# A change to a kernel

A Trainium2 kernel in raw Bass. Each change is traced through the code before it is run; then its result is given, and at the end why.

## The inputs

From the reference program:

~~~python
D_MODEL = 1024
BATCH = 1
SEQ = 128
DEPTH = 1
DEC_BATCH = 1
DEC_SEQ = 512
PAST_LEN = 128
GRID_W = 64
RET_HEADS = 4
RET_DK = 128
RET_DV = 256
RET_CHUNK = 128
HG_HEADS = 8
HG_DK = 128
HG_DV = 128
HG_CHUNK = 32
D_FF = 2816
N_MOD = 9
ROPE_BASE = 10000.0
EPS = 1e-6
RET_QK = RET_HEADS * RET_DK
RET_V = RET_HEADS * RET_DV
HG_KW = HG_HEADS * HG_DK
HG_VW = HG_HEADS * HG_DV
SPLITS = (RET_QK, RET_QK, RET_V, RET_V, HG_KW, HG_KW, HG_KW, HG_VW, HG_VW, D_MODEL, D_MODEL)
IN_WIDTH = sum(SPLITS)
kernel_name = 'hybrid_retention_hgrn2_diffusion_step'
_drawn_inputs = setup_inputs
def setup_inputs(seed: int = 0) -> dict:
    key = jax.random.key(seed)
    ks = jax.random.split(key, 24)
    f32 = jnp.float32
    def nrm(k, shape, scale):
        return jax.random.normal(k, shape, f32) * scale
    ret_base = jnp.asarray(np.log(2.0 ** (5.0 + np.arange(RET_HEADS)) - 1.0), f32)
    return {
        'x_prompt': nrm(ks[0], (BATCH, SEQ, D_MODEL), 1.0),
        'x_sample': nrm(ks[1], (DEC_BATCH, DEC_SEQ, D_MODEL), 1.0),
        'state_ret': nrm(ks[2], (DEC_BATCH, DEPTH, 2, RET_HEADS, RET_DK, RET_DV), 0.5),
        'state_hgrn': nrm(ks[3], (DEC_BATCH, DEPTH, 2, HG_HEADS, HG_DK, HG_DV), 0.5),
        'c': nrm(ks[4], (DEC_BATCH, D_MODEL), 1.0),
        'c_ctx': nrm(ks[5], (D_MODEL,), 1.0),
        'ada_w': nrm(ks[6], (DEPTH, D_MODEL, N_MOD * D_MODEL), 0.5 * D_MODEL ** -0.5),
        'ada_b': nrm(ks[7], (DEPTH, N_MOD * D_MODEL), 0.01),
        'norm_w': 1.0 + nrm(ks[8], (DEPTH, 3, D_MODEL), 0.01),
        'ffn1_w13': nrm(ks[9], (DEPTH, D_MODEL, 2 * D_FF), D_MODEL ** -0.5),
        'ffn1_w2': nrm(ks[10], (DEPTH, D_FF, D_MODEL), D_FF ** -0.5),
        'ffn2_w13': nrm(ks[11], (DEPTH, D_MODEL, 2 * D_FF), D_MODEL ** -0.5),
        'ffn2_w2': nrm(ks[12], (DEPTH, D_FF, D_MODEL), D_FF ** -0.5),
        'w_in': nrm(ks[13], (DEPTH, D_MODEL, IN_WIDTH), D_MODEL ** -0.5),
        'ret_decay': ret_base[None, None, :] + nrm(ks[14], (DEPTH, 2, RET_HEADS), 0.1),
        'hg_lb_logits': nrm(ks[15], (2, DEPTH + 1, HG_KW), 0.1),
        'hg_norm_w': 1.0 + nrm(ks[16], (DEPTH, HG_VW), 0.01),
        'w_ret_proj': nrm(ks[17], (DEPTH, RET_V, D_MODEL), RET_V ** -0.5),
        'w_hg_proj': nrm(ks[18], (DEPTH, HG_VW, D_MODEL), HG_VW ** -0.5),
        'w_o': nrm(ks[19], (DEPTH, D_MODEL, D_MODEL), D_MODEL ** -0.5),
        'final_norm_w': 1.0 + nrm(ks[20], (D_MODEL,), 0.01),
    }
def setup_inputs(seed=0):
    import zlib
    import numpy as np
    out = dict(_drawn_inputs(seed))
    spreads = {}
    factors = {'state_ret': 25.176,
     'state_hgrn': 31.125,
     'norm_w': 5.296,
     'hg_norm_w': 48.202,
     'final_norm_w': 34.274}
    for name, (base, spread) in spreads.items():
        noise = np.random.default_rng([zlib.crc32(name.encode()), seed]).standard_normal(out[name].shape)
        drawn = base * np.exp(spread * noise) if base else spread * noise
        out[name] = __import__('jax').numpy.asarray(drawn.astype(out[name].dtype))
    for name, factor in factors.items():
        out[name] = (out[name] * factor).astype(out[name].dtype)
    return out
~~~

## The kernel

This version passes the check below. Parts that the changes do not touch are left out, as marked.

~~~python
from contextlib import ExitStack
import numpy as np
import concourse.bass as bass
from concourse import mybir
F32 = mybir.dt.float32
F32R = mybir.dt.float32r
U32 = mybir.dt.uint32
ALU = mybir.AluOpType
ACT = mybir.ActivationFunctionType
P = 128
D_MODEL = 1024
KT = D_MODEL // P
CTX, LAT = 128, 512
T = CTX + LAT
NT = T // P
HT = T // 2
D_FF = 2816
RET_HEADS, RET_DK, RET_DV = 4, 128, 256
HG_HEADS, HG_DK, HG_DV = 8, 128, 128
# ... lines 20 to 26 left out
FF_CHUNKS = (6, 8, 8)
# ... lines 28 to 48 left out
class Stream:
# ... lines 50 to 60 left out
        for name, (steps, slot, _, base, _, _) in self.phase.items():
# ... lines 62 to 68 left out
    def index(self, name, p, i):
        _, slot, _, base, _, _ = self.phase[name]
        return base + i * len(slot) + p
    def after(self, name, p, i):
        return self.index(name, p, i) + 1 + CREDIT
# ... lines 74 to 92 left out
assert ADA.total + HEAD_PE == N_MOD * KT
C_NAMES = [("ada_b", 72), ("norm_w", 24), ("final_w", 8), ("hg_w", 8), ("lb", 32), ("decay", 8), ("kpos", 2)]
def shape_constants():
# ... lines 96 to 106 stand in the diff
    ang = np.concatenate([freq[:, None] * row, freq[:, None] * row, freq[:, None] * col, freq[:, None] * col])
# ... lines 108 to 113 stand in the diff
    masks = np.zeros((P, LEVELS, P), np.uint32)
    for u in range(LEVELS):
# ... lines 116 to 122 stand in the diff
    with ctx:
        def sb(name, shape, dt=F32, scope=ctx):
            return scope.enter_context(nc.sbuf_tensor(name, shape, dt))
        def sem(name):
            return ctx.enter_context(nc.semaphore(name))
        x = sb("x", [P, KT, T])
        h_hi, h_lo = sb("h_hi", [P, KT, T + 2], F32R), sb("h_lo", [P, KT, T + 2], F32R)
        w_hi = sb("w_hi", [P, SLOTS, KT * P], F32R)
        w_lo = sb("w_lo", [P, SLOTS, KT * P], F32R)
# ... lines 132 to 138 stand in the diff
        k_decay, c_decay = sb("k_decay", [P, 8]), sb("c_decay", [P, 8])
        soft = sb("soft", [P, 4, 16])
        scope = ExitStack()
        ada_pe = sb("ada_pe", [P, HEAD_PE, KT * P], F32, scope)
        scope.close()
        scope = ExitStack()
# ... lines 145 to 163 left out
        scope = ExitStack()
        q, k_f, k_b = (sb(n, [P, T], F32, scope) for n in ("hg_q", "hg_kf", "hg_kb"))
        g_f, g_b, b_f = (sb(n, [P, T], F32, scope) for n in ("hg_gf", "hg_gb", "hg_bf"))
        p_b = sb("hg_pb", [P, NT, P + 1], F32, scope)
        out_gate, out_sig = sb("hg_outgate", [P, T], F32, scope), sb("hg_outsig", [P, T], F32, scope)
        o_sq, o_rstd, o_gated = (sb(n, [P, T], F32, scope) for n in ("hg_osquare", "hg_orstd", "hg_ogated"))
# ... lines 170 to 176 left out
        s_fin, s_dec = sb("hg_sfin", [P, 2, P], F32, scope), sb("hg_sdec", [P, 2, NT], F32, scope)
        scope.close()
        o_ret = sb("o_ret", [P, KT, T], F32, mixer)
        scope = ExitStack()
        r_pre = pre
        r_rot = sb("ret_rot", [P, 2, T], F32, scope)
        r_tmp = sb("ret_tmp", [P, 2, T], F32, scope)
# ... lines 184 to 186 left out
        cos, sin = sb("cos", [P, T], F32, scope), sb("sin", [P, T], F32, scope)
        d_mat = sb("ret_d", [P, RET_HEADS, P], F32, scope)
        q_rows = sb("ret_qrows", [P, 8, P], F32, scope)
        r_ktok = sb("ret_ktok", [P, 2, 4, P], F32, scope)
# ... lines 191 to 196 stand in the diff
        hg_lo = sb("hg_lo", [P, KT, T], F32R, scope)
        sig_buf, hg_hi_a = sb("sig_buf", [P, 4, T], F32, scope), sb("hg_hi_a", [P, 2, T], F32R, scope)
# ... lines 199 to 204 left out
        dist = o_ret[:, 6, 0:P]
        upper, lower = o_ret[:, 6, P:2 * P], o_ret[:, 6, 2 * P:3 * P]
# ... lines 207 to 209 left out
        acc = [ctx.enter_context(nc.psum_tensor(f"acc{g}", [P, 2, 512], F32)) for g in range(2)]
        mix = [ctx.enter_context(nc.psum_tensor(f"mix{g}", [P, 2, 512], F32)) for g in range(2)]
        acc_v = [a[:, :, 0:HT] for a in acc]
        mix_v = [m[:, :, 0:HT] for m in mix]
        mix_r = [m[:].rearrange("p b n -> p (b n)") for m in mix]
        def halves(ap):
            return ap.rearrange("p (b n) -> p b n", b=2)
        loaded = [sem(f"slab_loaded{s}") for s in range(SLOTS)]
        hi_done, split_done, slab_done = sem("hi_done"), sem("split_done"), sem("slab_done")
        evacuated = [sem(f"acc_evacuated{g}") for g in range(2)]
        mixed = [sem(f"mix_evacuated{g}") for g in range(2)]
        in_c, in_crow, in_small, in_tab = sem("in_c"), sem("in_crow"), sem("in_small"), sem("in_tab")
        in_more = sem("in_more")
        in_x = [sem(f"in_x{n}") for n in range(2)]
        ada_pe_loaded = [sem(f"ada_pe_loaded{m}") for m in range(HEAD_PE)]
        ada_pe_done, silu_col_done = sem("ada_pe_done"), sem("silu_col_done")
        ones_set, silu_done = sem("ones_set"), sem("silu_done")
        ada_loaded = [sem(f"ada_loaded{s}") for s in range(ADA_SLOTS)]
        ada_read, ada_moved = sem("ada_read"), sem("ada_moved")
        small_done, small_act = sem("small_done"), sem("small_act")
        coef_done, head_coef = sem("coef_done"), sem("head_coef")
        half_done, half_evac = sem("half_slab_done"), sem("half_evacuated")
        zhi_done, zlo_done, z_pad, z_used = sem("zhi_done"), sem("zlo_done"), sem("z_pad"), sem("z_used")
        z_out, z_full = sem("z_out"), sem("z_full")
        sq_done, sq_summed, rstd_done, log_done = sem("sq_done"), sem("sq_summed"), sem("rstd_done"), sem("log_done")
        xn_done, hhi_done, hlo_done = sem("xn_done"), sem("hhi_done"), sem("hlo_done")
        uhi_done, ulo_done = sem("uhi_done"), sem("ulo_done")
        y_out, states_out = sem("y_out"), sem("states_out")
        pool_waited, dve_waited = sem("pool_waited"), sem("dve_waited")
        def load_slab(sp, name, p, i):
            slot = ST.phase[name][1][p]
            sp.wait_ge(split_done, ST.slot_clear(name, p, i))
            sp.dma_start(raw[:, slot, :], d["w"][ST.index(name, p, i)]).then_inc(loaded[slot], 16)
# ... lines 243 to 271 left out
        def project(pe, name, p, i, src_hi, src_lo, k_tiles=KT, ks=None, tiles_done=None):
            ks = ks or range(k_tiles)
            if ks[0] == 0:
                pe.wait_ge(split_done, ST.after(name, p, i))
# ... lines 276 to 280 left out
        def project_scaled(pe, name, n, use):
            z_hi, z_lo = Z_TILES[n]
            for p in range(Z_SLABS[n]):
                s, g = ST.phase[name][1][p], ST.phase[name][2][p]
                pe.wait_ge(split_done, ST.after(name, p, 0))
# ... lines 286 to 302 left out
        def tail_halves(pe, name, n, src_hi, src_lo, k_tiles, use):
            i = KT // 4 - 1
            for p in (2, 3):
                pe.wait_ge(split_done, ST.after(name, p, i))
# ... lines 307 to 313 left out
                        norm_pe(pe, n, 0, use)
        def projected(eng, name, p, i):
# ... lines 316 to 322 stand in the diff
            hg = [norm2[0], norm2[1] + 1]
            ret = [hg[0] + HG0 * HG_HEADS, hg[1] + HG1 * HG_HEADS]
            norm3 = [ret[0] + RT0 * RET_HEADS, ret[1] + RT1 * RET_HEADS]
            norm4 = [norm3[0], norm3[1] + 1]
        def mix_free(pe, g, n):
            pe.wait_ge(mixed[g], n)
        def load_ada(sp, m, slot):
            sp.wait_ge(ada_read, m + (1 if slot == 3 else 2))
            sp.dma_start(ada_raw[:, slot, :], d["ada"][m]).then_inc(ada_loaded[slot], 16)
        def load_ada_step(sp, name, i):
            per = dict((n, p) for n, _, p in ADA_PLAN)[name]
            m = ADA.first[name] + i * per
            for s in range(per):
                load_ada(sp, m + s, s)
# ... lines 337 to 340 left out
        head_mod = mix[0][:, 0, 0:4 * KT].rearrange("p (a k e) -> p a k e", a=2, e=2)
# ... lines 342 to 349 left out
        def head_coefs(dve):
            dve.wait_ge(ada_pe_done, KT)
            bias = small["ada_b"][:].rearrange("p (a k) -> p a k", k=KT)[:, 0:2, :].unsqueeze(3).to_broadcast([P, 2, KT, 2])
            dve.tensor_tensor(mod[:, 0:2, :, :], head_mod, bias, ALU.add).then_inc(mixed[0], 1)
            dve.wait_ge(mixed[0], Uses.norm2[0])
# ... lines 355 to 371 left out
        sq_added = sem("sq_added")
# ... lines 373 to 389 left out
        def square_act(act, n, k, b=None):
# ... lines 391 to 400 left out
            dst = sq_sum if k < 2 else square
            act.activation(dst[:, k % 2, span(b)], x[:, k, span(b)], ACT.Square).then_inc(sq_done, 1)
# ... lines 403 to 429 left out
        def norm_newton_dve(dve, n, b, use):
# ... lines 431 to 433 left out
            dve.scalar_tensor_tensor(out=shaped(log_ms, b), in0=mean_square(b), scalar=D_MODEL * EPS, in1=shaped(rstd, b),
                                     op0=ALU.add, op1=ALU.mult).then_inc(mixed[1], 1)
            dve.wait_ge(mixed[1], use + (b or 0) + 1)
# ... lines 437 to 467 left out
        def residual_tile(dve, name, i, p, part, b=None, n=0):
# ... lines 469 to 474 left out
            for lo, hi, e in {None: ((0, CTX, 0), (CTX, HT, 1), (HT, T, 1))}.get(b) or segments(b):
                src = acc[g][:, lo // HT, lo % HT:lo % HT + hi - lo]
# ... lines 477 to 494 left out
        def scaled_out_dve(dve, n, p, dst):
# ... lines 496 to 499 left out
            dve.tensor_tensor(halves(dst), acc_v[g], halves(rstd[:]), ALU.mult).then_inc(evacuated[g], 1)
# ... lines 501 to 566 left out
        def scaled_up_dve(dve, j):
            base = u_base(2, 0)
# ... lines 569 to 674 left out
        def head_pe(pe):
# ... lines 676 to 680 left out
            for p in range(2):
                pe.wait_ge(split_done, ST.after("up10", p, 0))
# ... lines 683 to 687 left out
        def up_act(act, f, c):
            name = f"up{f}{c}"
            act.preload_act_table_set("silu_and_others")
            with act.Fori(1 if name == "up20" else 0, FF_CHUNKS[c] // 2) as i:
                for half in range(2):
# ... lines 693 to 695 left out
                    act.activation(halves(gate_a[:]), acc_v[0], ACT.Silu).then_inc(evacuated[0], 1)
                    acc_read(act, name, pb, i)
                    act.activation(u_hi[:, j, 0:T], u_full[:], ACT.Copy).then_inc(uhi_done, 1)
        def up_dve(dve, f, c, base):
            name = f"up{f}{c}"
            with dve.Fori(1 if name == "up20" else 0, FF_CHUNKS[c] // 2) as i:
                for half in range(2):
# ... lines 703 to 705 left out
                    dve.wait_ge(ulo_done, base + j + 1)
                    dve.tensor_tensor(halves(u_full[:]), halves(gate_a[:]), acc_v[1], ALU.mult).then_inc(evacuated[1], 1)
                    dve.wait_ge(uhi_done, base + j + 1)
# ... lines 709 to 792 left out
        hg_sig, hg_gate, hg_key, hg_query, hg_og = (sem("hg_" + n) for n in ("sig", "gate", "key", "query", "og"))
        hg_ln, hg_scan, hg_arg, hg_exp, hg_qk = (sem("hg_" + n) for n in ("ln", "scan", "arg", "exp", "qk"))
        hg_lev, hg_ktok, hg_kv, hg_state = (sem("hg_" + n) for n in ("lev", "ktok", "kv", "state"))
        hg_o, hg_osq, hg_ss, hg_rstd, hg_out = (sem("hg_" + n) for n in ("o", "osq", "ss", "rstd", "out"))
        hg_vt, hg_sin_ld, hg_dec, hg_fin = (sem("hg_" + n) for n in ("vt", "sin", "dec", "fin"))
        hg_keyed = sem("hg_keyed")
# ... lines 799 to 804 left out
        def hg_evac(act, h, p):
# ... lines 806 to 812 left out
                act.wait_ge(hg_query, h)
            if again and p == O_:
# ... lines 815 to 821 stand in the diff
                act.wait_ge(z_out, Z_SLABS[1])
            for n, (src, dst, sc) in enumerate(((F_, g_f, 1.0), (B_, g_b, 1.0), (F_, k_f, -1.0), (B_, k_b, -1.0),
                                                (Q_, q, 1.0), (O_, out_sig, 1.0))):
                if again and n == 0:
                    act.wait_ge(hg_scan, 2 * h)
                if again and n == 2:
                    act.wait_ge(hg_arg, N_ARG * h)
                if again and n == 4:
                    act.wait_ge(hg_qk, N_QK * h)
                if again and n == 5:
                    act.wait_ge(hg_og, h)
                acc_read(act, "hg", src, h)
                act.activation(dst[:], pre[:, src, :], ACT.Sigmoid, scale=sc).then_inc(hg_sig, 1)
# ... lines 835 to 845 stand in the diff
        def hg_act(act, m, h, next_evac, slabs):
            split_hi_act(act, *slabs[0])
# ... lines 848 to 850 left out
            act.activation(v_tok[:].rearrange("p c t -> p (c t)"), mix_r[0][:, 0:T], ACT.Copy).then_inc(mixed[0], 1)
            for u in range(LEVELS):
# ... lines 853 to 855 left out
                if u in (1, 3, 5):
                    next_evac((1, 3, 5).index(u))
# ... lines 858 to 869 left out
            next_evac(3)
            for n in range(2):
                act.wait_ge(hg_ktok, 2 * m + n + 1)
                act.activation(k_tok[:, n].rearrange("p c t -> p (c t)"), mix_r[n][:, 0:4 * P],
# ... lines 874 to 890 stand in the diff
            act.activation(o_rstd[:], o_sq[:], ACT.Exp, scale=-0.5).then_inc(hg_rstd, 1)
        def hg_arguments(dve, m, u):
# ... lines 893 to 934 left out
        def hg_score_read(dve, m, u):
            dve.wait_ge(hg_lev, (LEVELS + 1) * m + u + 1)
            flat = att[:].rearrange("p c t -> p (c t)")
            if u == 0:
                dve.tensor_copy(flat, mix_r[0][:, 0:T]).then_inc(mixed[0], 1)
            else:
                g, before = (u - 1) % 2, (u - 1) // 2
                dve.wait_ge(mixed[g], (Uses.hg[0] + HG0 * m + 2 if g == 0 else Uses.hg[1] + HG1 * m + 1) + before)
                mask = masks[:, u - 1, :].unsqueeze(1).to_broadcast([P, NT, P])
                dve.sem_inc(dve_waited, 1)
                dve.copy_predicated(att[:], mask, tiles5(mix_r[u % 2][:, 0:T])).then_inc(mixed[u % 2], 1)
# ... lines 946 to 973 left out
        def hg_dve(dve, m, h, slabs):
# ... lines 975 to 990 left out
            dve.wait_ge(states_out, 16 * (m + 1))
            dve.tensor_copy(s_fin[:, 0, :], mix[0][:, 1, 0:P])
            dve.tensor_copy(s_fin[:, 1, :], mix[1][:, 1, 0:P]).then_inc(hg_fin, 1)
# ... lines 994 to 1005 left out
            dve.wait_ge(hg_o, m + 1)
            dve.wait_ge(hg_osq, m + 1)
            dve.wait_ge(hg_og, m + 1)
            dve.wait_ge(hg_out, m + 1)
            dve.scalar_tensor_tensor(out=o_gated[:], in0=mix_r[0][:, 0:T], scalar=small["hg_w"][:, bass.ds(m, 1)],
                                     in1=out_gate[:], op0=ALU.mult, op1=ALU.mult).then_inc(mixed[0], 1)
            dve.wait_ge(mixed[0], Uses.hg[0] + HG0 * (m + 1))
# ... lines 1013 to 1047 left out
        def hg_out_pe(pe, m):
            pe.wait_ge(hg_state, 6 * m + 6)
            pe.wait_ge(mixed[1], Uses.hg[1] + HG1 * m + 4)
# ... lines 1051 to 1058 left out
            last.then_inc(hg_o, 1)
        def hg_ss_pe(pe, m):
            pe.wait_ge(hg_osq, m + 1)
# ... lines 1062 to 1094 left out
            next_head(4, range(6, 8))
            hg_ss_pe(pe, m)
        part_hi, part_lo = sem("part_hi"), sem("part_lo")
# ... lines 1098 to 1104 stand in the diff
        tab_in, masks_in = sem("tab_in"), sem("masks_in")
        def ret_tables_load(act):
            act.wait_ge(hg_out, HG_HEADS + 1)
            act.wait_ge(states_out, 16 * (HG_HEADS + 1))
            for n, (dst, src) in enumerate(((cos[:], d["cos"]), (sin[:], d["sin"]), (dist, d["dist"]), (upper, d["upper"]),
                                            (lower, d["lower"]), (rows, d["rows"].rearrange("p (d t) -> p d t", d=2)))):
                act.dma_start(dst, src).then_inc(tab_in, 16)
        def ret_tables_act(act):
            act.wait_ge(tab_in, 16 * 6)
            for n in range(RET_HEADS):
# ... lines 1115 to 1117 left out
                act.activation(e_mat[n][:, 0, :], dist, ACT.Exp, scale=log_gam[:, n:n + 1])
                act.activation(e_mat[n][:, 1, :], dist, ACT.Exp, scale=log_gam[:, RET_HEADS + n:RET_HEADS + n + 1]).then_inc(rt_exp, 1)
        def ret_tables_dve(dve):
            for n in range(RET_HEADS):
                dve.wait_ge(rt_exp, n + 1)
                dve.tensor_tensor(e_mat[n][:, 0, :], e_mat[n][:, 0, :], upper, ALU.mult)
                dve.tensor_tensor(e_mat[n][:, 1, :], e_mat[n][:, 1, :], lower, ALU.mult).then_inc(rt_tmp, 1)
            for n in range(RET_HEADS):
                dve.wait_ge(rt_tmp, 2 + n + 1)
                dve.tensor_tensor(d_mat[:, n, :], e_mat[n][:, 0, :], e_mat[n][:, 1, :], ALU.add).then_inc(rt_dmat, 1)
        def ret_evac(act, h, p):
            projected(act, "ret", p, h)
# ... lines 1130 to 1134 left out
            if first and p in (K_, Q2_, V0_, V1_):
                pass
            elif p in (K_, Q2_):
                act.wait_ge(rt_kq, 2 * h)
            elif p in (V0_, V1_):
                act.wait_ge(rt_vt, 2 * h)
            else:
                act.wait_ge(rt_out, 2 * h + 1)
# ... lines 1143 to 1148 stand in the diff
                act.wait_ge(rt_vt, 2 * m + e + 1)
                act.activation(r_v[:, :, e, :], tiles5(mix_r[e][:, 0:T]), ACT.Copy).then_inc(mixed[e], 1)
            act.dma_start(r_sin[:], d["s_ret"][m]).then_inc(rt_sin_ld, 16)
# ... lines 1152 to 1155 left out
        def gate_evac(act, p, n, odd):
# ... lines 1157 to 1159 left out
            act.activation(halves(sig_buf[:, 2 * odd + p, :]), acc_v[p], ACT.Sigmoid).then_inc(evacuated[p], 1)
        def ret_act(act, m, h):
# ... lines 1162 to 1174 stand in the diff
                    act.activation(hg_hi[k], o_hg[:, k, :], ACT.Copy).then_inc(part_hi, 1)
            act.wait_ge(rt_fin, m + 1)
            act.dma_start(d["out_ret"][m], r_sfin[:]).then_inc(states_out, 16)
            if h is None:
                gate_evac(act, 0, 1, 1)
            act.preload_act_table_set("natural_log_exp_and_others")
            for e in range(2):
                act.wait_ge(rt_o, 2 * m + e + 1)
                act.activation(r_tmp[:, e, :], mix_r[e][:, 0:T], ACT.Square).then_inc(rt_osq, 1)
            if h is not None:
                ret_evac(act, h, V1_)
            act.wait_ge(rt_ss, m + 1)
            act.activation(halves(r_tmp[:, 0, :]), mix_v[0], ACT.Ln, bias=eps[:, 0:1], scale=1.0 / RET_DV).then_inc(mixed[0], 1)
            act.wait_ge(mixed[0], Uses.ret[0] + RT0 * (m + 1))
            act.activation(r_tmp[:, 1, :], r_tmp[:, 0, :], ACT.Exp, scale=-0.5).then_inc(rt_rstd, 1)
            if h is None:
                act.preload_act_table_set("sigmoid_and_others")
                gate_evac(act, 1, 1, 1)
            if h is not None:
# ... lines 1194 to 1196 left out
        def part_lo_dve(dve, name, k):
            src, hi, lo, before = (o_hg, hg_hi, hg_lo, 0) if name == "hg" else (o_ret, ret_hi_tiles, ret_lo, KT)
            dve.wait_ge(part_hi, before + k + 1)
            dve.tensor_tensor(lo[:, k, :], src[:, k, :], hi[k].bitcast(F32), ALU.subtract).then_inc(part_lo, 1)
        def ret_turn_dve(dve, m):
            first = isinstance(m, int) and m == 0
            if first:
# ... lines 1204 to 1215 stand in the diff
            for w in range(2):
                row = q_rows[:, bass.ds(RET_HEADS * w + m, 1), :].to_broadcast([P, 4, P])
                dve.tensor_tensor(r_qdec[:, w, :].rearrange("p (c t) -> p c t", c=4),
                                  r_rot[:, 1, CTX:T].rearrange("p (c t) -> p c t", c=4), row, ALU.mult).then_inc(rt_qdec, 1)
            dve.wait_ge(rt_sc, m + 1)
            dve.wait_ge(rt_dmat, RET_HEADS)
            dve.tensor_tensor(r_att[:], tiles5(mix_r[0][:, 0:T]), d_mat[:, bass.ds(m, 1), :].to_broadcast([P, NT, P]),
                              ALU.mult).then_inc(mixed[0], 1)
            dve.wait_ge(rt_kt, m + 1)
            kt5 = tiles5(mix_r[1][:, 0:T])
            dve.tensor_scalar(r_ktok[:, 0], kt5[:, 0:4, :], k_decay[:, bass.ds(m, 1)], None, ALU.mult)
            dve.tensor_scalar(r_ktok[:, 1, 0, :], kt5[:, 0, :], k_decay[:, bass.ds(RET_HEADS + m, 1)], None, ALU.mult)
            dve.tensor_scalar(r_ktok[:, 1, 1:4, :], kt5[:, 2:5, :], k_decay[:, bass.ds(RET_HEADS + m, 1)], None,
                              ALU.mult).then_inc(mixed[1], 1)
            dve.wait_ge(rt_kv, 2 * m + 2)
            dve.wait_ge(states_out, 16 * (HG_HEADS + m + 1))
            dve.wait_ge(rt_sin_ld, 16 * (m + 1))
            dve.tensor_copy(r_sfin[:, 0, :], mix_r[0][:, 0:RET_DV])
            dve.tensor_copy(r_sfin[:, 1, :], mix_r[1][:, 0:RET_DV]).then_inc(rt_fin, 1)
# ... lines 1235 to 1247 left out
            for e in range(2):
                dve.wait_ge(rt_osq, 2 * m + e + 1)
                acc_read(dve, "ret", G0_ + e, m)
                dve.tensor_tensor(r_pre[:, G0_ + e, :], mix_r[e][:, 0:T], r_pre[:, G0_ + e, :], ALU.mult).then_inc(mixed[e], 1)
            dve.wait_ge(mixed[1], Uses.ret[1] + RT1 * (m + 1))
            dve.wait_ge(mixed[0], Uses.ret[0] + RT0 * (m + 1))
            dve.wait_ge(rt_rstd, m + 1)
            for e in range(2):
                dve.tensor_tensor(o_ret[:, m * 2 + e, :], r_pre[:, G0_ + e, :], r_tmp[:, 1, :], ALU.mult).then_inc(rt_out, 1)
        def ret_vt_pe(pe, m):
            for e in range(2):
                acc_read(pe, "ret", V0_ + e, m)
                mix_free(pe, e, Uses.ret[e] + (RT0, RT1)[e] * m)
# ... lines 1261 to 1281 stand in the diff
            last.then_inc(rt_kt, 1)
# ... lines 1283 to 1291 stand in the diff
                last.then_inc(rt_kv, 1)
        def ret_out_pe(pe, m):
            pe.wait_ge(rt_qdec, 2 * m + 2)
            pe.wait_ge(rt_state, 6 * m + 6)
            for e in range(2):
                dv = slice(e * P, (e + 1) * P)
                for c in range(NT):
                    cols, lat = slice(c * P, (c + 1) * P), slice((c - 1) * P, c * P)
                    last = pe.matmul(mix_r[e][:, cols], r_v[:, c, e, :], r_att[:, c, :], start=True, stop=(c == 0))
                    if c:
                        for w in range(2):
                            n = c - 1 if w == 0 else 4 - c
                            st = r_sin[:, w, dv] if n == 0 else r_srun[:, w, n - 1, dv]
                            last = pe.matmul(mix_r[e][:, cols], st, r_qdec[:, w, lat], start=False, stop=(w == 1))
# ... lines 1306 to 1312 stand in the diff
                                     start=(e == 0), stop=(e == 1))
            last.then_inc(rt_ss, 1)
        def merge_dve(dve, n, odd):
            for p in range(2):
                acc_read(dve, *gate_slab(p, n))
                projected(dve, *branch_slab(p, n))
                gated = halves(sig_buf[:, 2 * odd + p, :])
                dve.tensor_tensor(gated, gated, acc_v[p], ALU.mult).then_inc(evacuated[p], 1)
            for p in range(2):
                acc_read(dve, *branch_slab(p, n))
# ... lines 1323 to 1330 left out
        def _(sp):
            sp.dma_start(c_col[:].rearrange("p k e -> p (k e)"), d["in_ccol"]).then_inc(in_c, 16)
            def head_tile(k):
                for part in range(2):
                    m = part * KT + k
                    sp.dma_start(ada_pe[:, m, :], d["ada_pe"][m]).then_inc(ada_pe_loaded[m], 16)
            def x_part(n):
                sp.dma_start(x[:, 4 * n:4 * n + 4, :], d["x"][:, 4 * n:4 * n + 4, :]).then_inc(in_x[n], 16)
# ... lines 1339 to 1346 left out
            load_slab(sp, "up10", 0, 0)
            head_tile(6)
            load_slab(sp, "up10", 1, 0)
            head_tile(7)
            load_slab(sp, "up10", 2, 0)
            sp.dma_start(c_row[:].rearrange("p e k -> p (e k)"), d["in_c"].to_broadcast([P, 2 * D_MODEL])).then_inc(in_crow, 16)
# ... lines 1353 to 1359 stand in the diff
            load_ada_step(sp, "up10", 0)
            for f in (1, 2):
                if f == 2:
                    for name in ("hg", "ret", "gpre", "gmid", "gend", "wo"):
                        steps, slots, _, _, _, _ = ST.phase[name]
                        with sp.Fori(0, steps) as i:
                            for p in range(len(slots)):
                                load_slab(sp, name, p, i)
                for c in range(len(FF_CHUNKS)):
                    for name, steps in ((f"up{f}{c}", FF_CHUNKS[c] // 2), (f"down{f}{c}", KT // 4)):
                        with sp.Fori(1 if name == "up10" else 0, steps) as i:
                            for p in range(4):
                                load_slab(sp, name, p, i)
                            if name in ADA.first:
                                load_ada_step(sp, name, i)
            for b in range(2):
                for k in range(KT):
                    sp.wait_ge(xn_done, TILES[3, b] + k + 1)
                    sp.dma_start(d["y"][:, k, span(b)], x[:, k, span(b)]).then_inc(y_out, 16)
            sp.wait_ge(y_out, 16 * 2 * KT)
            sp.wait_ge(states_out, 16 * (HG_HEADS + RET_HEADS + 1))
        @block.gpsimd
        def _(pool):
            pool.sem_inc(split_done, CREDIT)
            for name, steps, slots, _ in PHASES:
                if name == "hg":
                    split_hg(pool)
                    pool.wait_ge(hi_done, ST.index("ret", 0, 1))
                    pool.wait_ge(split_done, ST.index("ret", 0, 1) + CREDIT)
# ... lines 1389 to 1398 left out
                else:
                    with pool.Fori(1 if name == "ret" else 0, steps) as i:
# ... lines 1401 to 1403 left out
        def _(pe):
# ... lines 1405 to 1407 left out
            pe.sem_inc(mixed[0], 1)
            pe.sem_inc(mixed[1], 1)
            pe.wait_ge(ones_set, 1)
            pe.wait_ge(silu_col_done, 1)
            mix_free(pe, 0, Uses.norm1[0])
# ... lines 1413 to 1419 stand in the diff
                hg_body_pe(pe, h - 1, "hg", h)
            hg_body_pe(pe, HG_HEADS - 1, "ret", 0)
            project(pe, "ret", 5, 0, h_hi, h_lo)
# ... lines 1423 to 1429 stand in the diff
                ret_kv_pe(pe, h - 1)
                project(pe, "ret", 3, h, h_hi, h_lo)
                ret_out_pe(pe, h - 1)
                project(pe, "ret", 4, h, h_hi, h_lo)
                ret_ss_pe(pe, h - 1)
                project(pe, "ret", 5, h, h_hi, h_lo)
# ... lines 1436 to 1442 stand in the diff
            ret_kv_pe(pe, m)
            project(pe, "gpre", 2, 0, h_hi, h_lo)
# ... lines 1445 to 1466 left out
        def _(act):
            act.sem_inc(states_out, 16)
# ... lines 1469 to 1484 left out
            hg_start_act(act, 0)
            act.wait_ge(hi_done, ST.index("hg", 2, 1))
            with act.Fori(1, HG_HEADS) as h:
# ... lines 1488 to 1493 stand in the diff
            with act.Fori(1, RET_HEADS) as h:
                ret_act(act, h - 1, h)
            ret_act(act, RET_HEADS - 1, None)
            act.wait_ge(rt_out, 2 * RET_HEADS + 1)
            act.wait_ge(states_out, 16 * (HG_HEADS + RET_HEADS + 1))
# ... lines 1499 to 1514 left out
        def _(dve):
# ... lines 1516 to 1519 left out
            dve.memset(ones[:], 1.0).then_inc(ones_set, 1)
# ... lines 1521 to 1588 left out
def _down(w2, c):
    lo = sum(FF_CHUNKS[:c]) * P
    part = _tiles(w2[lo:lo + FF_CHUNKS[c] * P])
    return np.pad(part, ((0, 0), (0, 0), (0, KT * P - part.shape[2])))
def _up(w13, c):
    t = _tiles(w13)
    n = D_FF // P
    lo = sum(FF_CHUNKS[:c])
    ab = np.stack([t[lo:lo + FF_CHUNKS[c]], t[n + lo:n + lo + FF_CHUNKS[c]]], 1)
    return ab.reshape(-1, P, KT * P)
def kernel(**inputs):
# ... lines 1600 to 1606 left out
    ret = np.stack([rk, rq, rv[0::2], rv[1::2], rg[0::2], rg[1::2]], 1).reshape(-1, P, KT * P)
# ... lines 1608 to 1649 left out
    out_hg = r["out_hg_dram"].transpose(2, 0, 1, 3)[None, None]
    return (np.ascontiguousarray(y[:CTX])[None], np.ascontiguousarray(y[CTX:])[None],
            np.ascontiguousarray(out_ret), np.ascontiguousarray(out_hg))
~~~

## The check

Each version is built for the chip and then run in the instruction-level simulator with its race detector on. The run must end, and the outputs must be finite and agree with the reference within bounds. A version can fail by a data race, a semaphore race, a deadlock, NaN or inf, wrong values, a read of memory that it has not written, or a refusal by the build. The simulator fills memory that was never written with NaN and refuses most reads of bytes that still belong to an earlier tile.

## Change 1, to the kernel above

~~~diff
--- before.py
+++ after.py
@@ -96,11 +96,6 @@
     s, t = np.arange(P)[:, None], np.arange(P)[None, :]
     ident = (s == t).astype(np.float32)
     q = RET_DK // 4
-    perm = np.zeros((P, P), np.float32)
-    for base in (0, 2 * q):
-        for j in range(q):
-            perm[base + q + j, base + j] = -1.0
-            perm[base + j, base + q + j] = 1.0
     freq = np.float32(ROPE_BASE) ** (-np.arange(q, dtype=np.float32) / np.float32(q))
     n = np.arange(LAT)
     row, col = (n // GRID_W).astype(np.float32), (n % GRID_W).astype(np.float32)
@@ -108,6 +103,7 @@
     ang = ang.astype(np.float32)
     cos = np.concatenate([np.ones((P, CTX), np.float32), np.cos(ang)], 1)
     sin = np.concatenate([np.zeros((P, CTX), np.float32), np.sin(ang)], 1)
+    sin = np.where((np.arange(P) // q % 2 == 0)[:, None], -sin, sin).astype(np.float32)
     dist = np.abs(t - s).astype(np.float32)
     upper, lower = (t >= s).astype(np.float32), (t <= s).astype(np.float32)
     rows = np.stack([np.broadcast_to(t + 1, (P, P)), np.broadcast_to(P - t, (P, P))], 1).astype(np.float32)
@@ -116,7 +112,7 @@
         half = 1 << u
         masks[:, u, :] = (s // (2 * half) == t // (2 * half)) & (s // half != t // half)
     kpos = np.stack([P - 1 - np.arange(P), np.arange(P)], 1).astype(np.float32)
-    return dict(ident=ident, perm=perm, cos=cos, sin=sin, dist=dist, upper=upper, lower=lower,
+    return dict(ident=ident, cos=cos, sin=sin, dist=dist, upper=upper, lower=lower,
                 rows=rows.reshape(P, 2 * P), masks=masks.reshape(P, LEVELS * P)), kpos
 def build(nc, d):
     ctx = ExitStack()
@@ -132,7 +128,7 @@
         raw = sb("raw", [P, SLOTS, KT * P])
         small = {n: sb("in_" + n, [P, w]) for n, w in C_NAMES}
         mod = sb("mod", [P, N_MOD, KT, 2])
-        ident, perm, ones = sb("ident", [P, P]), sb("perm", [P, P]), sb("ones", [P, P])
+        ident, ones = sb("ident", [P, P]), sb("ones", [P, P])
         eps = sb("eps", [P, 1])
         lb, lb_rest = sb("lb", [P, 2 * KT]), sb("lb_rest", [P, 2 * KT])
         log_gam, gam_tmp = sb("log_gam", [P, 8]), sb("gam_tmp", [P, 5, 8])
@@ -191,6 +187,7 @@
         r_qdec = sb("ret_qdec", [P, 2, LAT], F32, scope)
         r_srun = sb("ret_srun", [P, 2, 3, RET_DV], F32, scope)
         r_sfin = sb("ret_sfin", [P, 2, RET_DV], F32, scope)
+        r_swap = sb("ret_swap", [P, 2, T], F32, scope)
         scope.close()
         mixer.close()
         scope = ExitStack()
@@ -316,7 +313,7 @@
             eng.wait_ge(slab_done, ST.after(name, p, i))
         def acc_read(eng, name, p, i):
             eng.wait_ge(evacuated[ST.phase[name][2][p]], ST.uses(name, p, i) + 1)
-        HG0, HG1, RT0, RT1 = 7, 6, 5, 4
+        HG0, HG1, RT0, RT1 = 7, 6, 4, 3
         class Uses:
             norm1 = [1, 1]
             norm2 = [norm1[0] + 1, norm1[1] + 1]
@@ -815,7 +812,7 @@
                 act.wait_ge(hg_og, h)
             g = ST.phase["hg"][2][p]
             act.activation(halves(pre[:, p, :]), acc_v[g], ACT.Copy).then_inc(evacuated[g], 1)
-        def hg_start_act(act, h, squares=None, evac=None):
+        def hg_start_act(act, h):
             act.preload_act_table_set("sigmoid_and_others")
             again = not (isinstance(h, int) and h == 0)
             if not again:
@@ -835,11 +832,9 @@
             if not again:
                 hg_evac(act, 0, V_)
             act.preload_act_table_set("natural_log_exp_and_others")
-            for n, (g, after) in enumerate(((g_f, squares), (g_b, evac))):
+            for n, g in enumerate((g_f, g_b)):
                 act.wait_ge(hg_gate, 2 * h + n + 1)
                 act.activation(g[:], g[:], ACT.Ln, bias=lb[:, bass.ds(KT * n + h, 1)]).then_inc(hg_ln, 1)
-                if after:
-                    after()
             act.wait_ge(hg_qk, N_QK * h + 1)
             for k in (k_f, k_b):
                 act.activation(k[:], k[:], ACT.Ln).then_inc(hg_ln, 1)
@@ -874,17 +869,15 @@
                                ACT.Copy).then_inc(mixed[n], 1)
             for slab in slabs[3:]:
                 split_hi_act(act, *slab)
-            def squares():
-                act.wait_ge(hg_fin, m + 1)
-                act.dma_start(d["out_hg"][m], s_fin[:]).then_inc(states_out, 16)
-                act.wait_ge(hg_o, m + 1)
-                act.activation(o_sq[:], mix_r[0][:, 0:T], ACT.Square).then_inc(hg_osq, 1)
             if h is not None:
-                hg_start_act(act, h, squares, lambda: next_evac(4))
-            else:
+                hg_start_act(act, h)
+            act.wait_ge(hg_fin, m + 1)
+            act.dma_start(d["out_hg"][m], s_fin[:]).then_inc(states_out, 16)
+            act.wait_ge(hg_o, m + 1)
+            act.activation(o_sq[:], mix_r[0][:, 0:T], ACT.Square).then_inc(hg_osq, 1)
+            next_evac(4)
+            if h is None:
                 act.preload_act_table_set("natural_log_exp_and_others")
-                squares()
-                next_evac(4)
             act.wait_ge(hg_ss, m + 1)
             act.activation(halves(o_sq[:]), mix_v[1], ACT.Ln, bias=eps[:, 0:1], scale=1.0 / HG_DV).then_inc(mixed[1], 1)
             act.wait_ge(mixed[1], Uses.hg[1] + HG1 * (m + 1))
@@ -1098,7 +1091,8 @@
         merge_done = sem("merge_done")
         ret_hi_tiles = [ret_hi[:, k, :] for k in range(KT)]
         K_, Q2_, V0_, V1_, G0_, G1_ = range(6)
-        rt_rot, rt_tmp, rt_kq, rt_sc = (sem("ret_" + n) for n in ("rot", "tmp", "kq", "scores"))
+        rt_tmp, rt_kq, rt_sc = (sem("ret_" + n) for n in ("tmp", "kq", "scores"))
+        rt_swapped = [sem(f"ret_swapped{w}") for w in range(2)]
         rt_kt, rt_kv, rt_qdec, rt_state = (sem("ret_" + n) for n in ("kt", "kv", "qdec", "state"))
         rt_o, rt_osq, rt_ss, rt_rstd, rt_out = (sem("ret_" + n) for n in ("o", "osq", "ss", "rstd", "out"))
         rt_vt, rt_sin_ld, rt_fin, rt_dmat, rt_exp = (sem("ret_" + n) for n in ("vt", "sin", "fin", "dmat", "exp"))
@@ -1143,6 +1137,12 @@
             g = ST.phase["ret"][2][p]
             func, scale = (ACT.Silu if p >= G0_ else ACT.Copy), (float(RET_DK) ** -0.5 if p == K_ else 1.0)
             act.activation(halves(r_pre[:, p, :]), acc_v[g], func, scale=scale).then_inc(evacuated[g], 1)
+        def ret_swap_act(act, m):
+            for w, p in enumerate((K_, Q2_)):
+                acc_read(act, "ret", p, m)
+                for b in range(4):
+                    lo, src = 32 * b, 32 * (b ^ 1)
+                    act.dma_start(r_swap[lo:lo + 32, w, :], r_pre[src:src + 32, p, :]).then_inc(rt_swapped[w], 16)
         def ret_v_act(act, m):
             act.wait_ge(rt_out, 2 * m + 1)
             for e in range(2):
@@ -1162,13 +1162,15 @@
             if h is not None:
                 for p in range(3):
                     ret_evac(act, h, p)
+                    if p == Q2_:
+                        ret_swap_act(act, h)
             else:
                 act.wait_ge(rt_kq, 2 * RET_HEADS)
                 gate_evac(act, 0, 0, 0)
                 for k in range(HG_EARLY):
                     if k == 2:
                         act.wait_ge(rt_qdec, 2 * RET_HEADS)
-                        act.wait_ge(mixed[0], Uses.ret[0] + RT0 * m + 3)
+                        act.wait_ge(mixed[0], Uses.ret[0] + RT0 * m + 2)
                     if k == 4:
                         gate_evac(act, 1, 0, 0)
                         act.wait_ge(rt_kv, 2 * RET_HEADS)
@@ -1204,12 +1206,11 @@
                 dve.wait_ge(tab_in, 16 * 6)
             dve.wait_ge(rt_out, 2 * m + 1)
             for w, (p, dst) in enumerate(((K_, 0), (Q2_, 1))):
-                dve.wait_ge(rt_rot, 2 * m + w + 1)
-                dve.tensor_tensor(halves(r_tmp[:, w, :]), mix_v[w], halves(sin[:]), ALU.mult).then_inc(mixed[w], 1)
                 acc_read(dve, "ret", p, m)
-                dve.tensor_tensor(r_rot[:, dst, :], r_pre[:, p, :], cos[:], ALU.mult).then_inc(rt_tmp, 1)
+                dve.tensor_tensor(r_rot[:, dst, :], r_pre[:, p, :], cos[:], ALU.mult)
+                dve.wait_ge(rt_swapped[w], 16 * 4 * (m + 1))
+                dve.tensor_tensor(r_tmp[:, w, :], r_swap[:, w, :], sin[:], ALU.mult).then_inc(rt_tmp, 1)
                 dve.wait_ge(rt_tmp, w + 1 if first else RET_HEADS + 2 * m + w + 1)
-                dve.wait_ge(mixed[w], (Uses.ret[w] + (RT0, RT1)[w] * m + 2))
                 dve.tensor_tensor(r_rot[:, dst, :], r_rot[:, dst, :], r_tmp[:, w, :], ALU.add).then_inc(rt_kq, 1)
         def ret_dve(dve, m, last):
             dve.wait_ge(rt_kq, 2 * m + 2)
@@ -1261,21 +1262,14 @@
                 for c in range(NT):
                     last = pe.transpose(mix_r[e][:, c * P:(c + 1) * P], r_pre[:, V0_ + e, c * P:(c + 1) * P], ident[:])
                 last.then_inc(rt_vt, 1)
-        def ret_rot_pe(pe, m):
-            for w, p in enumerate((K_, Q2_)):
-                acc_read(pe, "ret", p, m)
-                mix_free(pe, w, Uses.ret[w] + (RT0, RT1)[w] * m + 1)
-                for b in range(2):
-                    last = pe.matmul(mix[w][:, b, 0:HT], perm[:], r_pre[:, p, b * HT:(b + 1) * HT], start=True, stop=True)
-                last.then_inc(rt_rot, 1)
         def ret_scores_pe(pe, m):
             pe.wait_ge(rt_kq, 2 * m + 2)
-            mix_free(pe, 0, Uses.ret[0] + RT0 * m + 2)
+            mix_free(pe, 0, Uses.ret[0] + RT0 * m + 1)
             for c in range(NT):
                 cols = slice(c * P, (c + 1) * P)
                 last = pe.matmul(mix_r[0][:, cols], r_rot[:, 0, cols], r_rot[:, 1, cols], start=True, stop=True)
             last.then_inc(rt_sc, 1)
-            mix_free(pe, 1, Uses.ret[1] + RT1 * m + 2)
+            mix_free(pe, 1, Uses.ret[1] + RT1 * m + 1)
             for c in range(NT):
                 cols = slice(c * P, (c + 1) * P)
                 last = pe.transpose(mix_r[1][:, cols], r_rot[:, 0, cols], ident[:])
@@ -1283,9 +1277,9 @@
         def ret_kv_pe(pe, m):
             tiles = ((0, 1, 2, 3), (0, 2, 3, 4))
             for w in (1, 0):
-                mix_free(pe, 1, Uses.ret[1] + RT1 * m + 3)
+                mix_free(pe, 1, Uses.ret[1] + RT1 * m + 2)
                 if w == 0:
-                    mix_free(pe, 0, Uses.ret[0] + RT0 * m + 3)
+                    mix_free(pe, 0, Uses.ret[0] + RT0 * m + 2)
                 for j, c in enumerate(tiles[w]):
                     last = pe.matmul(mix_r[w][:, j * RET_DV:(j + 1) * RET_DV], r_ktok[:, w, j, :],
                                      r_v[:, c].rearrange("p e t -> p (e t)"), start=True, stop=True)
@@ -1306,7 +1300,7 @@
                 last.then_inc(rt_o, 1)
         def ret_ss_pe(pe, m):
             pe.wait_ge(rt_osq, 2 * m + 2)
-            mix_free(pe, 0, Uses.ret[0] + RT0 * m + 4)
+            mix_free(pe, 0, Uses.ret[0] + RT0 * m + 3)
             for b in range(2):
                 for e in range(2):
                     last = pe.matmul(mix[0][:, b, 0:HT], ones[:], r_tmp[:, e, b * HT:(b + 1) * HT],
@@ -1353,7 +1347,6 @@
             for n, w in C_NAMES[2:]:
                 sp.dma_start(small[n][:], d["in_" + n]).then_inc(in_more, 16)
             sp.dma_start(ident[:], d["ident"]).then_inc(in_tab, 16)
-            sp.dma_start(perm[:], d["perm"]).then_inc(in_tab, 16)
             load_slab(sp, "up10", 3, 0)
             sp.wait_ge(ada_pe_done, KT)
             sp.wait_ge(hlo_done, KT)
@@ -1413,7 +1406,7 @@
             head_pe(pe)
             for c in range(len(FF_CHUNKS)):
                 ff_pe(pe, 1, c, u_base(1, c), Uses.norm2[1])
-            pe.wait_ge(in_tab, 32)
+            pe.wait_ge(in_tab, 16)
             project_scaled(pe, "hg", 1, Uses.norm2[1])
             project(pe, "hg", 4, 0, h_hi, h_lo, tiles_done=(hlo_done, TILES[1, None]))
             with pe.Fori(1, HG_HEADS) as h:
@@ -1423,7 +1416,6 @@
             ret_vt_pe(pe, 0)
             with pe.Fori(1, RET_HEADS) as h:
                 project(pe, "ret", 0, h, h_hi, h_lo)
-                ret_rot_pe(pe, h - 1)
                 project(pe, "ret", 1, h, h_hi, h_lo)
                 ret_scores_pe(pe, h - 1)
                 project(pe, "ret", 2, h, h_hi, h_lo)
@@ -1436,7 +1428,6 @@
                 ret_vt_pe(pe, h)
             m = RET_HEADS - 1
             project(pe, "gpre", 0, 0, h_hi, h_lo)
-            ret_rot_pe(pe, m)
             project(pe, "gpre", 1, 0, h_hi, h_lo, ks=range(0, 5))
             ret_scores_pe(pe, m)
             project(pe, "gpre", 1, 0, h_hi, h_lo, ks=range(5, 8))
@@ -1488,6 +1479,7 @@
                 hg_act(act, h - 1, h, lambda p: hg_evac(act, h, p), hg_slabs(h))
             hg_act(act, HG_HEADS - 1, None, lambda p: ret_evac(act, 0, p), RET_SLABS)
             ret_tables_load(act)
+            ret_swap_act(act, 0)
             ret_evac(act, 0, 5)
             ret_v_act(act, 0)
             ret_tables_act(act)
~~~

### Trace

1. Hunks in order.
   - `perm` disappears from the host constants, SBUF and the DMA list.
   - `sin` rows get a sign by 32-partition block.
   - `r_swap` [P, 2, T] (5120 bytes per partition) joins the end of the ret scope.
   - RT0, RT1 go 5, 4 to 4, 3.
   - `hg_start_act` loses its callbacks. `hg_act` now issues the state DMA, the Square and `next_evac(4)` after it.
   - `rt_rot` goes and `rt_swapped[2]` comes.
   - `ret_swap_act` is new: eight SBUF-to-SBUF DMAs per head on the ACT queue.
   - The ret offsets on `mixed` drop by one in ACT and PE.
   - `ret_turn_dve` reads `r_swap`. `ret_rot_pe` and its calls go. `in_tab` is waited to 16.

2. Is the rotation the same function? The old matmul gives out[j] = sum over i of perm[i, j]·r[i]. With q = 32, out[base+j] = -r[base+32+j] and out[base+32+j] = r[base+j], for base 0 and 64. The new copy uses `src = 32 * (b ^ 1)`: block 0 from 32, 1 from 0, 2 from 96, 3 from 64. `np.arange(P) // q % 2 == 0` negates rows 0-31 and 64-95. Signs and sources agree. Context columns keep sin = 0 (or -0), so they pass through.

3. Who orders the DMA reads of `r_pre`? `ret_evac` writes `r_pre[:, p, :]` and increments `evacuated[g]`. The DMA follows `acc_read(act, "ret", p, m)` on that semaphore, so the write has completed, not merely been issued. For head 0 the callbacks of the last `hg_act` reach `next_evac(4)`, so slabs K_ and Q2_ are evacuated before `ret_swap_act(act, 0)`.

4. Does the completion count hold? Each w gets four DMAs of 16, so 64 per head, and DVE waits `16 * 4 * (m + 1)`: 64, 128, ..., 256. The Trainium skill's DMA page warns that two DMAs sharing a semaphore can satisfy an intermediate threshold early. Here the threshold is the full total of everything issued: head h's DMAs come after `ret_evac(h, K_)` waits `rt_kq >= 2*h`, and `rt_kq` reaches 2h only after DVE passed both swap waits of head h-1. No later head can fill an earlier count.

5. Write-after-read on `r_swap` and `r_pre`. At h = 1, `rt_kq >= 2` follows both adds of head 0. Each add waited on `rt_tmp`, incremented by the multiply that reads `r_swap`. So the overwrite is ordered after the read. K_ and Q2_ of `r_pre` are rewritten under the same wait, after the DMAs that read them finished. Heads 2 and 3 repeat this with 4 and 6.

6. In `ret_turn_dve` the multiply into `r_rot` no longer increments anything. Can the add read it early? The next DVE multiply writes `r_tmp[:, w, :]` and increments `rt_tmp`; the add waits for that. The Trainium skill calls VectorE strict FIFO, and says a next op that is not held starts early while one intervening op or a semaphore removes the stale read. Here there are both. The counts stay: head 0 gives 1 and 2, the tables bring 6, head 1 waits 4+2+1 = 7 and then 8.

7. Do `r_rot` and `r_tmp` lose a guard with `rt_rot`? DVE still waits `rt_out >= 2*m + 1`, after head m-1's final multiplies. These follow `rt_rstd`, hence `rt_ss`, the PE sums over `r_tmp`, and transitively the scores and transposes reading `r_rot`. Nothing remains in flight.

8. PSUM accounting on `mixed[0]`, per head: V copy 1, attention multiply 2, gated output 3, Ln 4. RT0 = 4 matches. Scores wait +1, kv +2, `ret_ss_pe` +3, Ln's end RT0*(m+1). On `mixed[1]`: V copy 1, `r_ktok` 2, gated output 3; RT1 = 3, with waits +1, +2 and the end. ACT's early hg wait moves from +3 to +2, still the attention multiply. At m = 3 the totals are 16 and 12 above the base, which norm3 takes from RT0 and RT1. Any offset in unprinted lines cannot be checked; all printed ones match.

9. Deadlock in the ret loop? ACT's evacuation of K_ for head h waits for turn h-1, whose swap was issued in the preceding call. Head 0's swap waits only on the ACT's own evacuations and on `ret_tables_load`, whose waits concern the finished hg phase. DVE waiting on `rt_swapped` holds PE in `ret_scores_pe`, but neither wait feeds the swap. No cycle there.

10. Memory under `r_swap`. It lies at the end of a scope overlaid on hg tiles. The first write comes after `act.wait_ge(hg_out, HG_HEADS + 1)` and the `states_out` wait, so the last hg output and state store are complete. Later tiles such as `sig_buf` and `hg_hi` are written only after `rt_kq >= 2 * RET_HEADS` on ACT, after the last `r_swap` read. Both multiply inputs, `r_swap` and `sin`, start at partition 0. The scope grows by 5120 bytes and 512 are given back; with SLOTS and several allocations unprinted, the total cannot be formed.

11. The hg reorder. Sigmoids were ahead of the Square before and still are. New constraints: the Square now also follows the waits `hg_gate` 2h+2 and `hg_qk` N_QK*h+1. Could DVE sit in `dve.wait_ge(hg_osq, m + 1)` before producing those? The old order already needed the first gate of head h before the Square, so DVE reaches head h's start before the tail. Whether the first `hg_qk` also precedes it is in left-out DVE lines. This stays the one open place.

12. PE against the reorder: `hg_out_pe` needs no Square, and `hg_ss_pe` comes after slab 4 is projected, whose accumulator was freed by earlier evacuations. In the loop the state store only moves later; DVE waits for it at the next head's `s_fin`. For the last head, `next_evac(4)` now precedes the log-table preload, and the Ln comes after that preload.

13. `in_tab`: only `ident` increments it in printed code, so 16 is the full count. No printed line names `perm` again.

14. Weighing: the rotation, counts, overwrites and PSUM offsets all close. The residual risks are a deadlock through `hg_osq` against `hg_qk`, and space. The riskiest new access is the DMA overwrite of `r_swap`, closed by `act.wait_ge(rt_kq, 2 * h)`. The forecast is a pass.

Verdict before the run: it passes the check (chance of passing: 77 in 100).

### Result

The version passed the check. It also gave the right result on a Trainium2 chip.

## Why change 1 passed

A near version failed with a semaphore race:

~~~text
SemaphoreRace: DVE (I-11709) waits for semaphore $196 ret_rot >= 64, which can be met by Activation (I-9968) (incremented it to 16), Activation (I-9969) (incremented it to 32), Activation (I-9970) (incremented it to 48), Activation (I-9971) (incremented it to 64) and also by Activation (I-9973) (incremented it to 80), Activation (I-9974) (incremented it to 96), Activation (I-9975) (incremented it to 112), Activation (I-9976) (incremented it to 128): on hardware the wait may pass after either.
~~~

From that version to this one (the hunks that bear on the fault; 5 others are left out):

~~~diff
--- before.py
+++ after.py
@@ -1097,5 +1092,6 @@
         ret_hi_tiles = [ret_hi[:, k, :] for k in range(KT)]
         K_, Q2_, V0_, V1_, G0_, G1_ = range(6)
-        rt_rot, rt_tmp, rt_kq, rt_sc = (sem("ret_" + n) for n in ("rot", "tmp", "kq", "scores"))
+        rt_tmp, rt_kq, rt_sc = (sem("ret_" + n) for n in ("tmp", "kq", "scores"))
+        rt_swapped = [sem(f"ret_swapped{w}") for w in range(2)]
         rt_kt, rt_kv, rt_qdec, rt_state = (sem("ret_" + n) for n in ("kt", "kv", "qdec", "state"))
         rt_o, rt_osq, rt_ss, rt_rstd, rt_out = (sem("ret_" + n) for n in ("o", "osq", "ss", "rstd", "out"))
@@ -1147,5 +1143,5 @@
                 for b in range(4):
                     lo, src = 32 * b, 32 * (b ^ 1)
-                    act.dma_start(r_swap[lo:lo + 32, w, :], r_pre[src:src + 32, p, :]).then_inc(rt_rot, 16)
+                    act.dma_start(r_swap[lo:lo + 32, w, :], r_pre[src:src + 32, p, :]).then_inc(rt_swapped[w], 16)
         def ret_v_act(act, m):
             act.wait_ge(rt_out, 2 * m + 1)
@@ -1213,5 +1209,5 @@
                 acc_read(dve, "ret", p, m)
                 dve.tensor_tensor(r_rot[:, dst, :], r_pre[:, p, :], cos[:], ALU.mult)
-                dve.wait_ge(rt_rot, 16 * 4 * (2 * m + w + 1))
+                dve.wait_ge(rt_swapped[w], 16 * 4 * (m + 1))
                 dve.tensor_tensor(r_tmp[:, w, :], r_swap[:, w, :], sin[:], ALU.mult).then_inc(rt_tmp, 1)
                 dve.wait_ge(rt_tmp, w + 1 if first else RET_HEADS + 2 * m + w + 1)
~~~

The place most easily broken is the count on the swap DMAs. `ret_swap_act` issues four DMAs for `K_` and then four for `Q2_`, with only an `acc_read` between the groups, which does not wait for the first group. The Trainium skill's DMA page says that two DMAs in flight on one semaphore can fill each other's count, so an intermediate value does not tell which bytes have landed.

The kernel keeps one semaphore per group: `.then_inc(rt_swapped[w], 16)` and `dve.wait_ge(rt_swapped[w], 16 * 4 * (m + 1))`. At head 0 each wait asks for 64, all that has been issued on that semaphore. The next head's DMAs come after `act.wait_ge(rt_kq, 2 * h)`, hence after both swap waits of the head before.

The near version put both groups on `rt_rot` and waited for `16 * 4 * (2 * m + w + 1)`, which is 64 at m = 0, w = 0. The message names that wait. I-9968 to I-9971 bring 16 to 64, and I-9973 to I-9976 bring 80 to 128, so increments of the `Q2_` group could meet the `K_` wait before `r_swap[:, 0, :]` had landed. The skill page and the message agree. No chip run of the near version is shown: not run.

The trace in hindsight. The forecast was right. Step 4 decided it: "the full total of everything issued", per `w`, with `rt_kq` holding back the next head. Recounted: 4 × 16 = 64 per head, 256 at head 3. It did not say that a semaphore shared by both `w` would break this, and step 14 named the `r_swap` overwrite as the riskiest access instead.

Step 11 rested on left-out DVE lines for `hg_osq` against `hg_qk`; the passing run settles that doubt, and the space doubt of step 10. Step 8's unprinted offsets are settled for the check as well.

To carry over. Where a matmul is replaced by groups of DMAs, check for each wait whether every increment of that semaphore that it does not count is ordered after the wait or after the increments that it counts; groups awaited separately while both are in flight need separate semaphores.
